# FFN input stage: the third early Strassen-style quad joins the early schedule, with its operands and split weights placed in different pools

A Trainium2 kernel in Tile, reviewed for correctness before it was run.

## The reference

~~~python
import jax, jax.numpy as jnp
from jax import lax
import numpy as np
D_MODEL = 1024
BATCH = 1
SEQ = 1024
DEPTH = 2
N_MIXERS = 2
D_TOK = 3 * D_MODEL // 4
D_MEM = D_MODEL - D_TOK
HG_EXPAND = 128
HG_HEADS = D_TOK // HG_EXPAND
HG_VDIM = D_TOK // HG_HEADS
HG_CHUNK = 64
GM_CHUNK = 128
GM_GROUPS = 6
GM_GDIM = D_TOK // GM_GROUPS
MEM_LEN = 256
MEM_HEADS = 4
MEM_HDIM = D_MEM // MEM_HEADS
D_FF = -(-8 * D_MODEL // (3 * 256)) * 256
N_A = (DEPTH + 1) // 2
N_B = DEPTH // 2
EPS = 1e-6
kernel_name = "hybrid_hgrn2_gmlp_memxattn"
def rmsnorm(x, g):
    xf = x.astype(jnp.float32)
    y = xf * lax.rsqrt(jnp.mean(xf * xf, axis=-1, keepdims=True) + EPS)
    return (y * g.astype(jnp.float32)).astype(x.dtype)
def hgrn2_mix(p, lb):
    B, S, _ = p.shape
    n = S // HG_CHUNK
    q, fz, iv, g = jnp.split(p.astype(jnp.float32), 4, axis=-1)
    lbf = lb.astype(jnp.float32)
    log_f = jnp.log(lbf + (1.0 - lbf) * jax.nn.sigmoid(fz))
    k = -jnp.expm1(log_f)
    def to_chunks(t, d):
        return t.reshape(B, n, HG_CHUNK, HG_HEADS, d).transpose(1, 0, 3, 2, 4)
    qc = to_chunks(q, HG_EXPAND)
    kc = to_chunks(k, HG_EXPAND)
    lc = to_chunks(log_f, HG_EXPAND)
    vc = to_chunks(iv, HG_VDIM)
    causal = jnp.tril(jnp.ones((HG_CHUNK, HG_CHUNK), dtype=bool))[None, None, :, :, None]
    def body(state, inp):
        qb, kb, vb, lg = inp
        b = jnp.cumsum(lg, axis=2)
        inter = jnp.einsum('bhtk,bhkv->bhtv', qb * jnp.exp(b), state)
        diff = b[:, :, :, None, :] - b[:, :, None, :, :]
        decay = jnp.where(causal, jnp.exp(jnp.minimum(diff, 0.0)), 0.0)
        scores = jnp.einsum('bhtk,bhsk,bhtsk->bhts', qb, kb, decay)
        intra = jnp.einsum('bhts,bhsv->bhtv', scores, vb)
        b_last = b[:, :, -1:, :]
        new_state = (jnp.exp(b_last[:, :, 0, :])[..., None] * state
                     + jnp.einsum('bhsk,bhsv->bhkv', kb * jnp.exp(b_last - b), vb))
        return new_state, inter + intra
    s0 = jnp.zeros((B, HG_HEADS, HG_EXPAND, HG_VDIM), jnp.float32)
    _, o = lax.scan(body, s0, (qc, kc, vc, lc))
    o = o.transpose(1, 0, 3, 2, 4).reshape(B, S, HG_HEADS, HG_VDIM)
    o = o * lax.rsqrt(jnp.mean(o * o, axis=-1, keepdims=True) + EPS)
    return o.reshape(B, S, D_TOK) * jax.nn.silu(g)
def gmlp_mix(p, ln_g, ln_b, ws, bs):
    B, S, _ = p.shape
    n = S // GM_CHUNK
    z = jax.nn.gelu(p.astype(jnp.float32), approximate=False)
    u, v = jnp.split(z, 2, axis=-1)
    mu = jnp.mean(v, axis=-1, keepdims=True)
    var = jnp.mean(jnp.square(v - mu), axis=-1, keepdims=True)
    v = (v - mu) * lax.rsqrt(var + EPS) * ln_g.astype(jnp.float32) + ln_b.astype(jnp.float32)
    v = v.reshape(B, n, GM_CHUNK, GM_GROUPS, GM_GDIM)
    w = ws.astype(jnp.float32) * jnp.tril(jnp.ones((GM_CHUNK, GM_CHUNK), jnp.float32))[None]
    sv = jnp.einsum('gts,bnsgc->bntgc', w, v) + bs.astype(jnp.float32).T[None, None, :, :, None]
    return u * sv.reshape(B, S, D_TOK)
def mem_attn(qm, mem, g, w_kv):
    B, S, _ = qm.shape
    m = rmsnorm(mem, g)
    kv = m @ w_kv
    k, v = jnp.split(kv, 2, axis=-1)
    k = k.reshape(B, MEM_LEN, MEM_HEADS, MEM_HDIM)
    v = v.reshape(B, MEM_LEN, MEM_HEADS, MEM_HDIM)
    q = qm.reshape(B, S, MEM_HEADS, MEM_HDIM)
    s = jnp.einsum('bshd,bmhd->bhsm', q, k).astype(jnp.float32) * (MEM_HDIM ** -0.5)
    pr = jax.nn.softmax(s, axis=-1)
    o = jnp.einsum('bhsm,bmhd->bshd', pr, v.astype(jnp.float32))
    return o.reshape(B, S, D_MEM)
def swiglu(h, w_in, w_out):
    a = h @ w_in
    gate, up = jnp.split(a, 2, axis=-1)
    return (jax.nn.silu(gate) * up) @ w_out
def setup_inputs(seed: int = 0) -> dict:
    key = jax.random.key(seed)
    ks = jax.random.split(key, 20)
    f32 = jnp.float32
    def nrm(k, shape, s):
        return jax.random.normal(k, shape, f32) * s
    return {
        "x": nrm(ks[0], (BATCH, SEQ, D_MODEL), 1.0),
        "mem": nrm(ks[1], (BATCH, MEM_LEN, D_MODEL), 1.0),
        "mix_norm": 1.0 + nrm(ks[2], (DEPTH, D_MODEL), 0.02),
        "mem_norm": 1.0 + nrm(ks[3], (DEPTH, D_MODEL), 0.02),
        "w_mem_kv": nrm(ks[4], (DEPTH, D_MODEL, 2 * D_MEM), D_MODEL ** -0.5),
        "w_out": nrm(ks[5], (DEPTH, D_TOK + D_MEM, D_MODEL), (D_TOK + D_MEM) ** -0.5),
        "hg_w_in": nrm(ks[6], (N_A, D_MODEL, 4 * D_TOK + D_MEM), D_MODEL ** -0.5),
        "hg_lb": nrm(ks[7], (DEPTH + 1, D_TOK), 0.5),
        "hg_onorm": 1.0 + nrm(ks[8], (N_A, D_TOK), 0.02),
        "gm_w_in": nrm(ks[9], (N_B, D_MODEL, 2 * D_TOK + D_MEM), D_MODEL ** -0.5),
        "gm_ln_g": 1.0 + nrm(ks[10], (N_B, D_TOK), 0.02),
        "gm_ln_b": nrm(ks[11], (N_B, D_TOK), 0.02),
        "gm_ws": nrm(ks[12], (N_B, GM_GROUPS, GM_CHUNK, GM_CHUNK), GM_CHUNK ** -0.5),
        "gm_bs": 1.0 + nrm(ks[13], (N_B, GM_GROUPS, GM_CHUNK), 0.02),
        "ffn_norm": 1.0 + nrm(ks[14], (DEPTH, D_MODEL), 0.02),
        "w_ffn_in": nrm(ks[15], (DEPTH, D_MODEL, 2 * D_FF), D_MODEL ** -0.5),
        "w_ffn_out": nrm(ks[16], (DEPTH, D_FF, D_MODEL), D_FF ** -0.5),
        "final_norm": 1.0 + nrm(ks[17], (D_MODEL,), 0.02),
    }
def reference(x, mem, mix_norm, mem_norm, w_mem_kv, w_out, hg_w_in, hg_lb, hg_onorm,
              gm_w_in, gm_ln_g, gm_ln_b, gm_ws, gm_bs, ffn_norm, w_ffn_in, w_ffn_out,
              final_norm):
    lb_all = jnp.cumsum(jax.nn.softmax(hg_lb.astype(jnp.float32), axis=0), axis=0)
    for i in range(DEPTH):
        h = rmsnorm(x, mix_norm[i])
        j = i // N_MIXERS
        if i % N_MIXERS == 0:
            p = h @ hg_w_in[j]
            tok = hgrn2_mix(p[..., :4 * D_TOK], lb_all[i]) * hg_onorm[j].astype(jnp.float32)
            qm = p[..., 4 * D_TOK:]
        else:
            p = h @ gm_w_in[j]
            tok = gmlp_mix(p[..., :2 * D_TOK], gm_ln_g[j], gm_ln_b[j], gm_ws[j], gm_bs[j])
            qm = p[..., 2 * D_TOK:]
        mo = mem_attn(qm, mem, mem_norm[i], w_mem_kv[i])
        heads = jnp.concatenate([tok, mo], axis=-1).astype(x.dtype)
        x = x + heads @ w_out[i]
        x = x + swiglu(rmsnorm(x, ffn_norm[i]), w_ffn_in[i], w_ffn_out[i])
    return rmsnorm(x, final_norm)
_first_inputs = setup_inputs
def setup_inputs(seed=0):
    import zlib
    import numpy as np
    out = dict(_first_inputs(seed))
    spreads = {}
    factors = {'mem_norm': 8.0,
     'hg_onorm': 5.107,
     'gm_ln_g': 8.0,
     'gm_ln_b': 8.0,
     'gm_bs': 6.528,
     'ffn_norm': 2.962,
     'final_norm': 2.87}
    for name, (base, spread) in spreads.items():
        noise = np.random.default_rng([zlib.crc32(name.encode()), seed]).standard_normal(out[name].shape)
        drawn = base * np.exp(spread * noise) if base else spread * noise
        out[name] = __import__('jax').numpy.asarray(drawn.astype(out[name].dtype))
    for name, factor in factors.items():
        out[name] = (out[name] * factor).astype(out[name].dtype)
    return out
_narrow_inputs = setup_inputs
def setup_inputs(seed=0):
    out = dict(_narrow_inputs(seed))
    wider = {'gm_ln_g': 8.31, 'gm_ln_b': 8.3, 'gm_bs': 6.9, 'final_norm': 3.23}
    for name, times in wider.items():
        mean = out[name].mean()
        out[name] = (mean + times * (out[name] - mean)).astype(out[name].dtype)
    return out
_drawn_inputs = setup_inputs
def setup_inputs(seed=0):
    import zlib
    import numpy as np
    out = dict(_drawn_inputs(seed))
    spreads = {}
    factors = {}
    for name, (base, spread) in spreads.items():
        noise = np.random.default_rng([zlib.crc32(name.encode()), seed]).standard_normal(out[name].shape)
        drawn = base * np.exp(spread * noise) if base else spread * noise
        out[name] = __import__('jax').numpy.asarray(drawn.astype(out[name].dtype))
    for name, factor in factors.items():
        out[name] = (out[name] * factor).astype(out[name].dtype)
    return out
~~~

## The kernel before

This version passed the check below.

Parts that the change does not touch are left out, as marked.

~~~python
from contextlib import ExitStack
import numpy as np
import concourse.bass as bass
import concourse.tile as tile
from concourse import mybir
from concourse._compat import with_exitstack
F32 = mybir.dt.float32
F32R = mybir.dt.float32r
U8 = mybir.dt.uint8
AF = mybir.ActivationFunctionType
ALU = mybir.AluOpType
AX = mybir.AxisListType
P = 128
D = 1024
S = 1024
HALF = 512
KB = D // P
D_TOK = 768
D_MEM = 256
HEADS = 6
M = 256
F_BLOCKS = 22
D_FF = F_BLOCKS * P
EPS = 1e-6
LEVELS = 7
MASKED = 5
MAIN_AHEAD = 2
LN_EXP_SET = 6
MEM_TAGS = [
# ... lines 30 to 32 left out
BESIDE = [
    [("head", 1), ("gate", 0)],
    [("head", 2), ("values", 1)],
    [("head", 3), ("gate", 1)],
    [("head", 4), ("values", 2)],
    [("head", 5), ("gate", 2)],
    [("gate", 3), ("gate", 4), ("gate", 5)],
]
ATT_STEPS = {1: 3, 3: 3, 5: 2, 6: 2, 7: 2}
MIX_STEPS = 15
AHEAD_STEP = 9
C_MIX, C_MEMN, C_FFN, C_FIN, C_ON, C_LNG, C_LNB, C_LB = 0, 16, 32, 48, 56, 62, 68, 74
N_COLS = 92
U_KV = [0, 4]
U_V0 = 8
U_HEAD = 14
U_QM = [32, 40]
U_V1 = 34
U_U = 42
U_WO = [48, 56]
U_FI = [64, 130]
U_FO = [108, 174]
N_UNITS = 196
@with_exitstack
def trunk(ctx: ExitStack, tc: tile.TileContext, xT, memT, wu, cols, wT, bs, ident_in, out):
    nc = tc.nc
    const = ctx.enter_context(tc.tile_pool(name="const", bufs=1))
    xp = ctx.enter_context(tc.tile_pool(name="xp", bufs=16))
    hp = ctx.enter_context(tc.tile_pool(name="hp", bufs=32))
    wp = ctx.enter_context(tc.tile_pool(name="wp", bufs=1))
    nrm = ctx.enter_context(tc.tile_pool(name="nrm", bufs=14))
    ps_mm = ctx.enter_context(tc.tile_pool(name="ps_mm", bufs=4, space=bass.MemoryType.PSUM))
    ps_sm = ctx.enter_context(tc.tile_pool(name="ps_sm", bufs=4, space=bass.MemoryType.PSUM))
    dram = ctx.enter_context(tc.tile_pool(name="dram", bufs=1, space=bass.MemoryType.DRAM))
    def mm_ps():
        return ps_mm.tile([P, HALF], F32, name="mm", tag="mm")
    def sm_ps():
        return ps_sm.tile([P, HALF], F32, name="sm", tag="sm")
    cl = const.tile([P, N_COLS], F32, name="cl")
    nc.sync.dma_start(out=cl, in_=cols)
    ones_d = const.tile([P, P], F32, name="ones_d")
    nc.vector.memset(ones_d, 1.0 / D)
    ones_v = const.tile([P, P], F32, name="ones_v")
    nc.vector.memset(ones_v, 1.0 / P)
    eps = const.tile([P, 1], F32, name="eps")
    nc.vector.memset(eps, EPS)
    gn = const.tile([P, C_LNG], F32, name="gn")
# ... lines 80 to 86 left out
    for h in range(HEADS):
        for kind, n in BESIDE[h]:
            order += {
                "head": [U_HEAD + 3 * n, U_HEAD + 3 * n + 1],
                "gate": [U_HEAD + 3 * n + 2],
                "values": [U_V0 + 2 * n, U_V0 + 2 * n + 1],
            }[kind]
# ... lines 94 to 106 left out
    def load_unit():
        u = order[state["n"]]
        state["n"] += 1
        if u not in raws:
            fetch_unit()
        raw = raws.pop(u)
        halves = [raw[:, i * HALF : (i + 1) * HALF] for i in range(2)]
        ready[u] = [elsewhere[u](x) if u in elsewhere else wsplit(x) for x in halves]
    def raw_tile():
        return wp.tile([P, 1024], F32, name="raw", tag="raw", bufs=3)
    def wsplit(src):
        hi = wp.tile([P, HALF], F32R, name="wh", tag="wh", bufs=9)
        nc.scalar.copy(hi, src)
        lo = wp.tile([P, HALF], F32R, name="wl", tag="wl", bufs=9)
        nc.vector.tensor_tensor(lo, src, hi.bitcast(F32), op=ALU.subtract)
        return hi, lo
    def wcut(w, at, n=P):
        return cut(w[at // HALF], slice(at % HALF, at % HALF + n))
    def unit(u):
        while u not in ready:
            load_unit()
        at = min(order.index(u) + MAIN_AHEAD, len(order) - 1)
        while state["n"] <= at and order[state["n"]] is not None:
            load_unit()
        return ready[u]
    def split(src, pool=hp, tag="h"):
        bufs = {"bufs": 24} if tag == "e" else {}
        hi = pool.tile([P, HALF], F32R, name="hi", tag=tag, **bufs)
        nc.scalar.copy(hi, src)
        lo = pool.tile([P, HALF], F32R, name="lo", tag=tag, **bufs)
        nc.vector.tensor_tensor(lo, src, hi.bitcast(F32), op=ALU.subtract)
        return hi, lo
    def mm3(ps, a, b, first, last):
        (ah, al), (bh, bl) = a, b
        nc.tensor.matmul(ps, ah, bh, start=first, stop=False)
        nc.tensor.matmul(ps, ah, bl, start=False, stop=False)
        nc.tensor.matmul(ps, al, bh, start=False, stop=last)
# ... lines 144 to 151 left out
    def fm_steps(u, acts, kbs=range(KB), bank=mm_ps):
# ... lines 153 to 155 left out
        for i, kb in enumerate(kbs):
            mm3(ps, wcut(w, kb * P), acts[kb], i == 0, i == len(kbs) - 1)
            yield ps
    def ntile(name):
        return nrm.tile([P, HALF], F32, name=name, tag="n")
# ... lines 161 to 164 left out
    class Sum:
        def __init__(self, adder=None, n=HALF, reload=True, pool=nrm, tag="n", bufs=None):
            self.acc, self.tails, self.adder, self.n, self.reload = None, [], adder or nc.gpsimd, n, reload
            self.count = 0
            self.at = (pool, {"tag": tag} if bufs is None else {"tag": tag, "bufs": bufs})
        def add(self, src, last=False):
            if self.acc is None:
                sq = nrm.tile([P, HALF], F32, name="acc", tag="n")[:, : self.n]
            else:
                sq = self.at[0].tile([P, HALF], F32, name="sq", **self.at[1])[:, : self.n]
            square = nc.scalar.activation(sq, src, AF.Square)
            self.square = square if self.reload else None
            if self.acc is None:
                self.acc = sq
            elif last:
# ... lines 180 to 183 left out
        def rstd(self):
            ps = sm_ps()[:, : self.n]
            parts = [self.acc] + self.tails
            for i, x in enumerate(parts):
                nc.tensor.matmul(ps, ones_d, x, start=i == 0, stop=i == len(parts) - 1)
            return rsqrt(ps, self.square, self.n)
        def rstd_t(self):
# ... lines 191 to 193 left out
            for t in range(nt):
                for i, x in enumerate(parts):
                    nc.tensor.matmul(
                        ps[:, t : t + 1], x[:, t * P : (t + 1) * P], ones_d[:, 0:1],
                        start=i == 0, stop=i == len(parts) - 1,
                    )
            return rsqrt(ps, None, nt)
# ... lines 201 to 204 left out
    def spread(r, nt):
        rb = nrm.tile([P, HALF], F32, name="rb", tag="n")[:, : nt * P]
# ... lines 207 to 211 left out
    def rsqrt(ps, after, n=HALF):
        r = nrm.tile([P, HALF], F32, name="r", tag="n")[:, :n]
        a = nrm.tile([P, HALF], F32, name="a", tag="n")[:, :n]
        if after is not None:
            with tc.issue_after(after.ins):
                load_log_tables()
# ... lines 218 to 226 left out
    def normed_split(xs, r, cols, place, **where):
        res, before = [], None
        for x, c in zip(xs, cols):
            hf = place()
            nc.vector.scalar_tensor_tensor(hf, x, gain(c), r, op0=ALU.mult, op1=ALU.mult)
            if before is not None:
                res.append((before, split(before, **where)))
            before = hf
        return res + [(before, split(before, **where))]
    load_log_tables()
    xin = [[], []]
    def load_x(half, kb):
        t = xp.tile([P, HALF], F32, name="xin", tag="x")
# ... lines 240 to 251 left out
    ident = const.tile([P, P], F32, name="ident")
# ... lines 253 to 256 left out
    acts = [None, None]
    sums = [Sum(nc.vector, reload=False), Sum(nc.vector, reload=False)]
    def gained(half):
        acts[half] = []
        for kb in range(KB):
            x = xin[half][kb]
            hi = hp.tile([P, HALF], F32R, name="hi", tag="h")
            nc.scalar.activation(hi, x, AF.Copy, scale=gain(C_MIX + kb))
            lo = hp.tile([P, HALF], F32R, name="lo", tag="h")
            nc.vector.scalar_tensor_tensor(lo, x, gain(C_MIX + kb), hi.bitcast(F32), op0=ALU.mult, op1=ALU.subtract)
            acts[half].append((hi, lo))
            sums[half].add(x)
    def norms_in(half):
        rt = const.tile([P, 4], F32, name=f"rt{half}")
        nc.vector.tensor_copy(rt, sums[half].rstd_t())
        r = ntile("r")
        nc.scalar.copy(r, spread(rt, 4))
        return r, rt
    gained(0)
    def together(*chains):
        chains = list(chains)
        while chains:
            chains = [c for c in chains if next(c, chains) is not chains]
    kTs = [None, None]
    def attention(layer, pool, qm, b, half, into):
        both = [[], []]
        q, k = split(qm, nrm, "n"), kTs[layer]
        yield
        for tp in range(2):
# ... lines 286 to 296 left out
            for j, ps in enumerate(pss):
                st = pool.tile([P, 8], F32, name="st", tag="st", bufs=4)
                nc.vector.tensor_reduce(st[:, 0:2], ps.rearrange("p (i m) -> p i m", i=2), axis=AX.X, op=ALU.max)
                nc.vector.tensor_scalar(st[:, 2:4], st[:, 0:2], -0.125, None, op0=ALU.mult)
                pr = pool.tile([P, 2, M], F32, name="pr", tag="pr", bufs=4)
# ... lines 302 to 312 left out
        for mb in range(2):
            for j in range(2):
# ... lines 315 to 319 left out
                pts = ntile("pts") if mb else pool.tile([P, HALF], F32, name="pts", tag="pts", bufs=2)
# ... lines 321 to 324 left out
        for mb in range(2):
            for j in range(2):
                nc.tensor.matmul(
                    po[j * 64 : j * 64 + 64, :], vm[layer][:, mb, b * P + j * 64 : b * P + j * 64 + 64], turned[2 * mb + j],
                    start=(mb == 0), stop=(mb == 1),
                )
        yield
        o = xp.tile([P, HALF], F32, name="mo", tag="x")
        nc.scalar.copy(o, po)
        into[half][6 + b] = o
    def out_proj(layer, ex, heads, x_old, k_order):
        hs = [[None] * KB, [None] * KB]
        for half in range(2):
            for kb in k_order:
                hs[half][kb] = split(heads[half][kb])
        xn = [[None] * KB, [None] * KB]
        sums = [Sum(), Sum()]
        LAG, EARLY = 5, 3
        for d in (2, 3):
            elsewhere[U_WO[layer] + d] = lambda x: split(x, ex, "e")
        seq = [(i, 0) for i in range(LAG)]
        for i in range(KB):
            seq.append((i, 1))
            if i + LAG < KB:
                seq.append((i + LAG, 0))
        a_last = seq.index((KB - 1, 0))
        EARLY_AT = a_last - 2
        for n, (d, half) in enumerate(seq):
            t = xp.tile([P, HALF], F32, name="xn", tag="x")
            tc.keep_in_program_order(nc.sync.dma_start(out=t, in_=x_old[d, half]))
            ps = fm_unit(U_WO[layer] + d, hs[half], k_order)
            nc.vector.tensor_tensor(t, ps, t, op=ALU.add)
            xn[half][d] = t
            sums[half].add(t)
            if n == EARLY_AT:
                quads = [Quad(layer, i, ex) for i in range(EARLY)]
                for name in "12":
                    for q in quads:
                        q.weights(name)
                for q in quads[:2]:
                    q.early_sums()
            if n == a_last:
                ra = sums[0].rstd()
        first = normed_split(
            xn[0], ra, [C_FFN + layer * KB + kb for kb in range(KB)],
            lambda: ex.tile([P, HALF], F32, name="hfa", tag="e", bufs=24),
        )
        return xn, first, sums[1], quads
    class Quad:
        def __init__(self, layer, n, early=None):
            u1 = U_FI[layer] + n // 2 * 4 + n % 2
            r1 = raw_tile()
            nc.sync.dma_start(out=r1, in_=wu[u1])
            self.early = early
            if early is not None and n < 2:
                r2 = [early.tile([P, HALF], F32, name="r2", tag="e", bufs=24) for _ in range(2)]
                for i in range(2):
                    nc.sync.dma_start(out=r2[i], in_=wu[u1 + 2][:, i * HALF : (i + 1) * HALF])
                self.a = {"21": r2[0], "22": r2[1]}
            else:
                self.a = {}
            self.a["11"], self.a["12"] = r1[:, :HALF], r1[:, HALF:]
            self.u2, self.w = u1 + 2, {}
        def second(self):
            r2 = raw_tile()
            nc.sync.dma_start(out=r2, in_=wu[self.u2])
            self.a["21"], self.a["22"] = r2[:, :HALF], r2[:, HALF:]
        def early_sums(self):
            a = self.a
            self.weights("4")
            nc.vector.tensor_tensor(a["22"], a["21"], a["22"], op=ALU.add)
            nc.vector.tensor_tensor(a["21"], a["11"], a["21"], op=ALU.subtract)
            nc.vector.tensor_tensor(a["11"], a["22"], a["11"], op=ALU.subtract)
            nc.vector.tensor_tensor(a["12"], a["12"], a["11"], op=ALU.subtract)
            a["5"], a["7"], a["6"], a["3"] = a["22"], a["21"], a["11"], a["12"]
        def sums(self):
            a = self.a
            a["7"] = ntile("s3")
            nc.vector.tensor_tensor(a["7"], a["11"], a["21"], op=ALU.subtract)
            nc.vector.tensor_tensor(a["21"], a["21"], a["22"], op=ALU.add)
            nc.vector.tensor_tensor(a["11"], a["21"], a["11"], op=ALU.subtract)
            nc.vector.tensor_tensor(a["12"], a["12"], a["11"], op=ALU.subtract)
            a["5"], a["6"], a["3"] = a["21"], a["11"], a["12"]
        def weights(self, names):
            for name in names:
                src = self.a[{"1": "11", "2": "12", "4": "22"}.get(name, name)]
                self.w[name] = split(src, self.early, "e") if self.early is not None and name in "12" else wsplit(src)
        def product(self, name, ps, acts, start=False):
            for i in range(4):
                (ah, al), (bh, bl) = cut(self.w[name], slice(i * P, (i + 1) * P)), acts[i]
                for k, (a, b) in enumerate(((ah, bh), (ah, bl), (al, bh))):
                    nc.tensor.matmul(
                        ps, a, b, start=start and i == 0 and k == 0, stop=i == 3 and k == 2, skip_group_check=True
                    )
        def head(self, acts):
            self.head1(acts)
            self.head2(acts)
        def head1(self, acts):
            self.b = mm_ps()
            self.product("1", self.b, acts["1"], True)
            self.c11 = ntile("c11")
            nc.scalar.copy(self.c11, self.b)
        def head2(self, acts, bank=mm_ps):
            a = bank()
            self.product("2", a, acts["2"], True)
            nc.vector.tensor_tensor(self.c11, a, self.c11, op=ALU.add)
        def step(self, name, acts, early=False):
            if name == "3":
                if early:
                    self.c = sm_ps()
                self.product("3", self.c, acts, early)
                if early:
                    self.p = ntile("c22")
                    nc.scalar.copy(self.p, self.c)
                else:
                    nc.vector.tensor_tensor(self.u, self.c, self.u, op=ALU.add)
            elif name == "5":
                if not early:
                    self.c = sm_ps()
                self.product("5", self.c, acts, not early)
                if early:
                    nc.vector.tensor_tensor(self.p, self.c, self.p, op=ALU.subtract)
                else:
                    self.p = ntile("c22")
                    nc.scalar.copy(self.p, self.c)
            elif name == "6":
                self.product("6", self.b, acts)
                self.u = ntile("c12")
                if early:
                    nc.scalar.copy(self.u, self.b)
                    nc.vector.tensor_tensor(self.u, self.c, self.u, op=ALU.add)
# ... lines 456 to 462 left out
    def ffn_in(layer, ex, xn, first, rest, quads, hd):
        col = C_FFN + layer * KB
        t = {"1": [first[i][1] for i in range(4)], "2": [first[4 + i][1] for i in range(4)]}
        def normed_b(kb):
            hf = ntile("hfb")
            nc.vector.scalar_tensor_tensor(hf, xn[1][kb], gain(col + kb), r, op0=ALU.mult, op1=ALU.mult)
            return hf
        def ready_b(name):
            if name == "3":
                b22 = [normed_b(4 + i) for i in range(4)]
                t["b22"] = b22
                t["3"] = [split(x) for x in b22]
            elif name == "5":
                t["b12"] = [normed_b(i) for i in range(4)]
                for i in range(4):
                    nc.vector.tensor_tensor(first[i][0], t["b12"][i], first[i][0], op=ALU.subtract)
                t["5"] = [split(first[i][0]) for i in range(4)]
            elif name == "6":
                for i in range(4):
                    nc.vector.tensor_tensor(first[i][0], t["b22"][i], first[i][0], op=ALU.subtract)
                t["6"] = [split(first[i][0], ex, "e") for i in range(4)]
            elif name == "7":
                for i in range(4):
                    nc.vector.tensor_tensor(t["b12"][i], t["b22"][i], t["b12"][i], op=ALU.subtract)
                t["7"] = [split(t["b12"][i], ex, "e") for i in range(4)]
            else:
                t["4"] = []
                for i in range(4):
                    d = ntile("t4")
                    nc.gpsimd.tensor_tensor(d, first[4 + i][0], first[i][0], op=ALU.subtract)
                    t["4"].append(d)
                t["4"] = [split(x, ex, "e") for x in t["4"]]
        def finish(n, q, gate):
            f = n // 2 * 2
            if gate is None:
                q.c21 = ntile("c21")
                for src, dst in ((q.b, q.c21), (q.c11, q.c11), (q.u, q.u), (q.p, q.p)):
                    nc.scalar.activation(dst, src, AF.Silu)
                return
            places = ((q.b, gate.c21, f + 1, 0), (q.c11, gate.c11, f, 0), (q.u, gate.u, f, 1), (q.p, gate.p, f + 1, 1))
            for src, g, block, half in places:
                nc.vector.tensor_tensor(g, src, g, op=ALU.mult)
                nc.sync.dma_start(out=hd[block, half], in_=g)
        early = quads[:2]
        for i, q in enumerate(quads):
            q.head1(t)
            if i == 1:
                r = rest.rstd()
        for i, q in enumerate(quads):
            q.head2(t, (mm_ps, sm_ps)[i % 2])
        ahead = iter("35674")
        for _ in range(2):
            name = next(ahead)
            for q in early:
                q.weights(name)
        following = iter("35674")
        ready_b(next(following))
        for name in "35674":
            if name != "4":
                ready_b(next(following))
            if name == "6":
                for q in quads[2:]:
                    q.second()
                    q.early_sums()
            for q in early:
                q.step(name, t[name], True)
            then = next(ahead, "4")
            if then != "4":
                for q in early:
                    q.weights(then)
        finish(0, early[0], None)
        finish(1, early[1], early[0])
        gate = None
        for n in range(2, F_BLOCKS):
            if n < len(quads):
                q = quads[n]
                q.weights("6573")
            else:
                q = Quad(layer, n)
                q.second()
                q.weights("12")
                q.sums()
                q.weights("65734")
                q.head(t)
            for name in "65734":
                q.step(name, t[name])
            finish(n, q, gate)
            gate = q if n % 2 == 0 else None
    def ffn_out(layer, ex, xn, hd, done):
        FH = F_BLOCKS // 2
        LOADS, OPS, CUT = 6, 2, 4
        one, two = slice(0, HALF), slice(HALF, 2 * HALF)
        u0 = U_FO[layer]
        s, t, b12, b22, b21 = ({} for _ in range(5))
        raw, w, h = {}, {}, {}
        sub = lambda o, a, b: nc.vector.tensor_tensor(o, a, b, op=ALU.subtract)
        def hidden(f, half, pool):
            x = pool.tile([P, HALF], F32, name="hid", **({"tag": "h"} if pool is hp else {"tag": "e", "bufs": 24}))
            nc.sync.dma_start(out=x, in_=hd[f, half])
            return x
        def rows(units, cols):
            x = raw_tile().rearrange("p (u c) -> p u c", c=HALF)
            for i, u in enumerate(units):
                nc.sync.dma_start(out=x[:, i], in_=wu[u0 + u][:, cols])
            return [x[:, i] for i in range(len(units))]
        def in_pairs(p, f, cols):
            if f % 2 == 0:
# ... lines 570 to 572 left out
        def load(p, f):
            if p == "1":
                s[f] = hp.tile([P, HALF], F32, name="s", tag="h")
# ... lines 576 to 590 left out
        def operands(p, f):
# ... lines 592 to 610 left out
            else:
                a, b = raw.pop((p, f)), b21[f]
                if p == "4":
                    sub(b, b, t[f])
            w[p, f], h[p, f] = wsplit(a), split(b)
        steps = [(p, f) for p in "1563724" for f in range(FH)]
        sums = [Sum(), Sum(reload=layer == 0)]
        block = {"1": (0, 1), "5": (1, 0), "6": (0, 0), "3": (0, 0), "7": (1, 0), "2": (0, 1), "4": (1, 1)}
        def product(p, f, d, start, sl=slice(0, HALF)):
            (ah, al), (bh, bl) = cut(w[p, f], slice(d * P, (d + 1) * P)), cut(h[p, f], sl)
            for k, (a, b) in enumerate(((ah, bh), (ah, bl), (al, bh))):
                nc.tensor.matmul(
                    banks[d][:, sl], a, b, start=start and f == 0 and k == 0, stop=f == FH - 1 and k == 2,
                    skip_group_check=True,
                )
        def add(p, d, total, sl=slice(0, HALF), last=False):
            db, half = block[p]
            x = xn[half][4 * db + d][:, sl]
            nc.vector.tensor_tensor(x, banks[d][:, sl], x, op=ALU.add)
            if total is not None:
                total.add(x, last)
        for i in range(LOADS):
# ... lines 633 to 635 left out
        for n, (p, f) in enumerate(steps):
            if n + LOADS < len(steps):
                load(*steps[n + LOADS])
            if n + OPS < len(steps):
                operands(*steps[n + OPS])
            if p == "4" and f in (FH - 4, FH - 2) and layer == 0:
                if order[state["n"]] is None:
                    state["n"], state["fetched"] = state["n"] + 1, state["fetched"] + 1
                load_unit()
            if f == 0:
# ... lines 646 to 650 left out
                banks = x_banks if p in "1674" else y_banks
            if layer == 1 and p == "4" and f >= CUT:
                if f == FH - 1:
                    for _ in chain:
                        pass
                    for sl in (slice(0, 256), slice(256, HALF)):
                        total = sums[1].piece(sl)
                        for d in range(4):
                            for g in range(CUT, FH):
# ... lines 660 to 666 left out
            if f == FH - 1:
                for d in range(4):
                    add(p, d, sums[block[p][1]] if p in "3724" else None)
                if p == "2":
                    chain = done(0, sums[0].rstd(), slice(0, HALF))
            if p == "4" and f > 1:
                next(chain, None)
        def second_half():
            for _ in done(1, sums[1].rstd(), slice(0, HALF)):
                pass
        return second_half
    lb = const.tile([P, HEADS], F32, name="lb")
    oml = const.tile([P, HEADS], F32, name="oml")
    lt = const.tile([P, 24], F32, name="lt")
# ... lines 681 to 684 left out
    for i in range(3):
        nc.vector.tensor_tensor(le[:, i], l3[:, i], lt[:, :6], op=ALU.subtract)
    nc.scalar.activation(lt[:, 6:24], lt[:, 6:24], AF.Exp)
    nc.vector.tensor_tensor(lt[:, :6], le[:, 0], le[:, 1], op=ALU.add)
# ... lines 689 to 693 left out
    with tc.tile_pool(name="m0", bufs=1) as mp:
        vt = {}
        def v_steps(pair, halves=(0, 1)):
            ws = [unit(U_V0 + 2 * pair), unit(U_V0 + 2 * pair + 1)]
            for half in halves:
                tiles = [xp.tile([P, HALF], F32, name="v", tag="x") for _ in range(2)]
# ... lines 700 to 719 left out
        def memory(layer):
            mh = []
            for i in range(4):
                pair = []
                where = MEM_TAGS[layer][i]
                for tag, bufs in where:
                    n = 2 * HALF // len(where)
                    t = (nrm if tag == "n" else mp).tile([P, n], F32R, name="mh", tag=tag, bufs=bufs)
                    pair += [t[:, j : j + HALF] for j in range(0, n, HALF)]
                for j in range(2):
                    sl, g = slice(j * M, (j + 1) * M), gain(C_MEMN + layer * KB + 2 * i + j)
                    nc.scalar.activation(pair[0][:, sl], mt[i][:, sl], AF.Copy, scale=g)
                    nc.vector.scalar_tensor_tensor(
                        pair[1][:, sl], mt[i][:, sl], g, pair[0][:, sl].bitcast(F32), op0=ALU.mult, op1=ALU.subtract
                    )
                mh.append(pair)
# ... lines 736 to 738 left out
        for half in range(2):
# ... lines 740 to 743 left out
            for b in range(2):
                t = xp.tile([P, HALF], F32, name="qm", tag="x")
                nc.vector.tensor_tensor(t, pss[b], r, op=ALU.mult)
                qm[b, half] = t
            if half == 0:
# ... lines 749 to 752 left out
                for i in range(4):
                    t = xp.tile([P, HALF], F32, name="memt", tag="x")
# ... lines 755 to 766 left out
        mrt = const.tile([P, 2], F32, name="mrt")
# ... lines 768 to 771 left out
        kvs = dram.tile([2, P, 2, M], F32, name="kvs")
        for layer in range(2):
            mh = mhs[layer]
            if layer == 0:
                mhs[1] = memory(1)
            def macts(kb, c0, n):
                return cut(mh[kb // 2], slice((kb % 2) * M + c0, (kb % 2) * M + c0 + n))
            kt, v = (mp.tile([P, 2, M], F32, name=n, **({} if layer == 0 else {"tag": "pr", "bufs": 4})) for n in ("kt", "vm"))
            for b in range(2):
                w = unit(U_KV[layer] + b)
                ps = mm_ps()
                for kb in range(KB):
                    mm3(ps[:, :M], wcut(w, kb * P), macts(kb, 0, M), kb == 0, kb == KB - 1)
                nc.vector.tensor_tensor(kt[:, b, :], ps[:, :M], mr, op=ALU.mult)
            ws = [unit(U_KV[layer] + 2), unit(U_KV[layer] + 3)]
            for b in range(2):
                ps = mm_ps()
# ... lines 789 to 795 left out
            vm.append(v)
            if layer == 1:
                nc.sync.dma_start(out=kvs[0], in_=kt)
                nc.sync.dma_start(out=kvs[1], in_=v)
        mk = mp.tile([P, MASKED, 8, 32], U8, name="mk")
        for l in range(MASKED):
            n = 1 << l
            t = ntile("mkf")[:, :64]
            v = t.rearrange("p (b n) -> p b n", n=n)
            tc.keep_in_program_order(nc.gpsimd.memset(t, 1.0))
            for base, step, sgn in ((0, -2 * n, 1), (n - 1, 2 * n, -1)):
                nc.gpsimd.affine_select(
                    out=v, in_=v, pattern=[[step, 64 // n], [0, n]], compare_op=ALU.is_ge, fill=0.0,
                    base=base, channel_multiplier=sgn,
                )
            for u in range(2):
                rows = slice(64 * u, 64 * u + 64)
                nc.gpsimd.tensor_copy(
                    mk[rows, l], t[rows, 32 * u : 32 * u + 32].unsqueeze(1).broadcast_to([64, 8, 32])
                )
        id64 = mp.tile([P, 64], F32, name="id64")
        nc.vector.tensor_tensor(id64, ident[:, :64], ident[:, 64:], op=ALU.add)
        sc = mp.tile([P, 8, P], F32, name="sc")
        nc.gpsimd.memset(sc, 0.0)
        kTs[0] = split(kT[0].rearrange("p b m -> p (b m)"), nrm, "n")
        pre = {}
        def head_steps(h):
            f = mp.tile([P, S], F32, name="f", tag="f", bufs=2)
            q = mp.tile([P, S], F32, name="q", tag="q", bufs=2)
# ... lines 825 to 852 left out
        def gated(h, half):
            if (h, half) in gates and heads[half][h] is not None:
                o = heads[half][h]
                nc.vector.tensor_tensor(o, o, gates.pop((h, half)), op=ALU.mult)
        NC = S // P
        def head_mix(h):
            f, q = pre[h]
            k = mp.tile([P, S], F32, name="k", tag="k", bufs=1)
            nc.vector.tensor_scalar(k, f, -1.0, 1.0, op0=ALU.mult, op1=ALU.add)
            scd = mp.tile([P, NC, 64], F32, name="scd", tag="scd", bufs=1)
# ... lines 863 to 887 left out
            for l in range(LEVELS):
                n = 1 << l
                ps = sm_ps()
                if l < LEVELS - 1:
# ... lines 892 to 903 left out
                    else:
# ... lines 905 to 909 left out
                        for at in (0, 64):
                            nc.gpsimd.tensor_copy(sc[at : at + 64, :, at : at + 64], scd[at : at + 64])
                else:
                    for c in range(NC):
# ... lines 914 to 925 left out
                if l in (0, LEVELS - 1):
                    new = mp.tile([P, nb], F32, name=f"tot{l}", tag=f"tot{l}", bufs=1 if l == 0 else 2)
# ... lines 928 to 942 left out
            def updates(half):
# ... lines 944 to 949 left out
                for c in range(4):
                    cs, n = slice(c * P, (c + 1) * P), 4 * half + c
                    before.append(s)
                    new = mp.tile([P, P], F32, name="s", tag="s", bufs=5)
                    if s is None:
                        nc.vector.tensor_copy(new, pu[:, cs])
                    else:
                        nc.vector.scalar_tensor_tensor(new, s, tot[:, n : n + 1], pu[:, cs], op0=ALU.mult, op1=ALU.add)
                    s = new
            def outputs(half):
                v, po = vt[h, half], sm_ps()
                for c in range(4):
                    cs, n = slice(c * P, (c + 1) * P), 4 * half + c
                    if before[n] is not None:
                        nc.tensor.matmul(po[:, cs], before[n], qd[:, n * P : (n + 1) * P], start=True, stop=False)
                    nc.tensor.matmul(po[:, cs], v[:, cs], sc[:, n], start=before[n] is None, stop=True)
                sq = nrm.tile([P, HALF], F32, name="sq", tag="n")
                pos[half] = po, sq, nc.scalar.activation(sq, po, AF.Square)
# ... lines 968 to 986 left out
        def all_beside(h):
            for kind, n in BESIDE[h]:
                yield from {"head": head_steps, "gate": gate_steps, "values": v_steps}[kind](n)
        for _ in head_steps(0):
            pass
        costs = {"head": 2 * 4 * KB, "gate": 2 * 2 * KB, "values": 8 * KB}
        with tc.manual_schedule(engines={mybir.EngineType.PE}):
            atts = [attention(0, mp, qm[h // 2, h % 2], h // 2, h % 2, heads) for h in range(4)]
            next(atts[0])
            for h in range(HEADS):
# ... lines 997 to 1000 left out
                for step in range(MIX_STEPS):
                    if step == AHEAD_STEP and h + 1 < 4:
                        next(atts[h + 1])
                    while spent < per_step * (step + 1):
                        cost = next(beside, None)
                        if cost is None:
                            break
                        spent += cost
# ... lines 1009 to 1014 left out
    xs = dram.tile([KB, 2, P, HALF], F32, name="xs")
    hd = [dram.tile([F_BLOCKS, 2, P, HALF], F32, name=f"hd{i}") for i in range(2)]
    with tc.tile_pool(name="e0", bufs=1) as ex:
        xn, first, rest, quads = out_proj(0, ex, heads, xT, [6, 7, 0, 1, 2, 3, 4, 5])
        ffn_in(0, ex, xn, first, rest, quads, hd[0])
        nxt = [None, None]
        def to_layer1(half, r, sl):
# ... lines 1022 to 1030 left out
    with tc.tile_pool(name="m1", bufs=1) as mp:
        for k, part in enumerate((kT, vm)):
            part[1] = mp.tile([P, 2, M], F32, name=f"kv{k}")
            nc.sync.dma_start(out=part[1], in_=kvs[k])
        kTs[1] = split(kT[1].rearrange("p b m -> p (b m)"), nrm, "n")
        vz = [[mp.tile([P, D_TOK], F32, name="vz", tag="vz", bufs=8) for _ in range(4)] for _ in range(2)]
        bn = nrm.tile([P, HALF], F32, name="bn", tag="n")[:, :144].rearrange("p (t c s) -> p t c s", c=3, s=6)
# ... lines 1038 to 1051 left out
        wt = mp.tile([P, HEADS, P], F32, name="wt")
        nc.sync.dma_start(out=wt, in_=wT)
        tri = nrm.tile([P, HALF], F32, name="tri", tag="n")[:, :P]
        nc.gpsimd.memset(tri, 1.0)
        nc.gpsimd.affine_select(
            out=tri, in_=tri, pattern=[[1, P]], compare_op=ALU.is_ge, fill=0.0, base=0, channel_multiplier=-1
        )
        nc.vector.tensor_tensor(wt, wt, tri.unsqueeze(1).broadcast_to([P, HEADS, P]), op=ALU.mult)
        bg = mp.tile([P, HEADS, P], F32, name="bg")
        nc.sync.dma_start(out=bg.rearrange("p g t -> p (g t)"), in_=bs.partition_broadcast(P))
        lb128 = mp.tile([P, HEADS], F32, name="lb128")
# ... lines 1063 to 1072 left out
        for b in range(2):
            for half in range(2):
                ps = fm_unit(U_QM[1] + b, acts[half])
                t = xp.tile([P, HALF], F32, name="qm", tag="x")
                nc.scalar.copy(t, ps)
                qm[b, half] = t
        mv = mp.tile([P, 8, 2], F32, name="mv")
        for t in range(8):
            nc.vector.bn_aggr(mv[:, t, :], bn[:, t].rearrange("p c s -> p (c s)"))
        va = mp.tile([P, 8], F32, name="va")
        vr = mp.tile([P, 8], F32, name="vr")
# ... lines 1084 to 1091 left out
        for half in range(2):
            for t in range(4):
                n = half * 4 + t
                nc.vector.tensor_scalar(
                    vz[half][t], vz[half][t], mv[:, n, 0:1], vr[:, n : n + 1], op0=ALU.subtract, op1=ALU.mult
                )
            for g in range(HEADS):
# ... lines 1099 to 1104 left out
                o = xp.tile([P, HALF], F32, name="sv", tag="x")
# ... lines 1106 to 1111 left out
        def u_units():
            for g in range(HEADS):
                for half in range(2):
                    ps = fm_unit(U_U + g, acts[half])
                    u = nrm.tile([P, HALF], F32, name="sq", tag="n")
# ... lines 1117 to 1130 left out
    with tc.tile_pool(name="e1", bufs=1) as ex:
        xn, first, rest, quads = out_proj(1, ex, heads, xs, [6, 7, 0, 1, 2, 3, 4, 5])
        ffn_in(1, ex, xn, first, rest, quads, hd[1])
        def final(half, r, sl):
            for d in range(KB):
                o = xn[half][d][:, sl]
                if half == 0:
                    nc.scalar.activation(o, o, AF.Copy, scale=gain(C_FIN + d))
                    nc.gpsimd.tensor_tensor(o, o, r, op=ALU.mult)
                else:
                    nc.vector.scalar_tensor_tensor(o, o, gain(C_FIN + d), r, op0=ALU.mult, op1=ALU.mult)
# ... lines 1142 to 1190 left out
def kernel(**inputs):
# ... lines 1192 to 1195 left out
    for name, a in _pack(inputs).items():
        a = np.ascontiguousarray(a)
        arrays[f"in_{name}_dram"] = a
        args.append(nc.dram_tensor(f"in_{name}_dram", a.shape, mybir.dt.from_np(a.dtype), kind="ExternalInput").ap())
    args.append(nc.dram_tensor("out_0_dram", (KB, 2, P, HALF), F32, kind="ExternalOutput").ap())
# ... lines 1201 to 1206 left out
~~~

## The change

The first three weight quads of the FFN input product now all follow the early order 3, 5, 6, 7, 4, so the tensor engine has three products to run on each activation combination as it becomes ready. The third quad loads its second weight unit into the `e` slots up front, like the first two. To keep the `e` and `wh`/`wl` rings balanced, a per-quad table `apart` says which split weights live in `e` and which go through `wsplit`. The differences for operand 4 move from GpSimd to the vector engine, and the later loop handles only quads from the fourth on.

~~~diff
--- before.py
+++ after.py
@@ -360,9 +360,9 @@
                 quads = [Quad(layer, i, ex) for i in range(EARLY)]
                 for name in "12":
                     for q in quads:
                         q.weights(name)
-                for q in quads[:2]:
+                for q in quads:
                     q.early_sums()
             if n == a_last:
                 ra = sums[0].rstd()
         first = normed_split(
@@ -375,9 +375,10 @@
             u1 = U_FI[layer] + n // 2 * 4 + n % 2
             r1 = raw_tile()
             nc.sync.dma_start(out=r1, in_=wu[u1])
             self.early = early
-            if early is not None and n < 2:
+            self.apart = "" if early is None else ("124", "12", "")[n]
+            if early is not None:
                 r2 = [early.tile([P, HALF], F32, name="r2", tag="e", bufs=24) for _ in range(2)]
                 for i in range(2):
                     nc.sync.dma_start(out=r2[i], in_=wu[u1 + 2][:, i * HALF : (i + 1) * HALF])
                 self.a = {"21": r2[0], "22": r2[1]}
@@ -407,9 +408,9 @@
             a["5"], a["6"], a["3"] = a["21"], a["11"], a["12"]
         def weights(self, names):
             for name in names:
                 src = self.a[{"1": "11", "2": "12", "4": "22"}.get(name, name)]
-                self.w[name] = split(src, self.early, "e") if self.early is not None and name in "12" else wsplit(src)
+                self.w[name] = split(src, self.early, "e") if name in self.apart else wsplit(src)
         def product(self, name, ps, acts, start=False):
             for i in range(4):
                 (ah, al), (bh, bl) = cut(self.w[name], slice(i * P, (i + 1) * P)), acts[i]
                 for k, (a, b) in enumerate(((ah, bh), (ah, bl), (al, bh))):
@@ -488,9 +489,9 @@
             else:
                 t["4"] = []
                 for i in range(4):
                     d = ntile("t4")
-                    nc.gpsimd.tensor_tensor(d, first[4 + i][0], first[i][0], op=ALU.subtract)
+                    nc.vector.tensor_tensor(d, first[4 + i][0], first[i][0], op=ALU.subtract)
                     t["4"].append(d)
                 t["4"] = [split(x, ex, "e") for x in t["4"]]
         def finish(n, q, gate):
             f = n // 2 * 2
@@ -502,9 +503,9 @@
             places = ((q.b, gate.c21, f + 1, 0), (q.c11, gate.c11, f, 0), (q.u, gate.u, f, 1), (q.p, gate.p, f + 1, 1))
             for src, g, block, half in places:
                 nc.vector.tensor_tensor(g, src, g, op=ALU.mult)
                 nc.sync.dma_start(out=hd[block, half], in_=g)
-        early = quads[:2]
+        early = quads
         for i, q in enumerate(quads):
             q.head1(t)
             if i == 1:
                 r = rest.rstd()
@@ -519,32 +520,25 @@
         ready_b(next(following))
         for name in "35674":
             if name != "4":
                 ready_b(next(following))
-            if name == "6":
-                for q in quads[2:]:
-                    q.second()
-                    q.early_sums()
             for q in early:
                 q.step(name, t[name], True)
             then = next(ahead, "4")
             if then != "4":
                 for q in early:
                     q.weights(then)
         finish(0, early[0], None)
         finish(1, early[1], early[0])
-        gate = None
-        for n in range(2, F_BLOCKS):
-            if n < len(quads):
-                q = quads[n]
-                q.weights("6573")
-            else:
-                q = Quad(layer, n)
-                q.second()
-                q.weights("12")
-                q.sums()
-                q.weights("65734")
-                q.head(t)
+        finish(2, early[2], None)
+        gate = early[2]
+        for n in range(len(quads), F_BLOCKS):
+            q = Quad(layer, n)
+            q.second()
+            q.weights("12")
+            q.sums()
+            q.weights("65734")
+            q.head(t)
             for name in "65734":
                 q.step(name, t[name])
             finish(n, q, gate)
             gate = q if n % 2 == 0 else None
~~~

## The check

The check is the build for the chip, then a run in the instruction-level simulator with its race detector on. The run must end, and the outputs must be finite and agree with the reference within bounds. The ways it can end:

A. it passes
B. a data race: two accesses to the same memory (SBUF, PSUM or DRAM) that nothing orders, a PSUM bank conflict among them
C. a semaphore race: a wait that different increments can meet, or an increment or clear that is not ordered with a wait and can change what the wait sees
D. deadlock or hang: instructions wait on each other for ever, whether the build finds the cycle, the simulator stops, or the run times out
E. NaN or inf turns up in an output or on the way
F. wrong values: finite, but they differ from the reference by more than the check allows
G. a read of memory that was never written or still holds another tile's data, or an access out of bounds
H. the build refuses the kernel: no space, an operand or instruction that the hardware rules do not allow, or a check of the builder such as low-precision accumulation
I. the chip stops the program with an error

## The review, before the run

The risk is slot lifetime. `e` has 24 slots, `h` 32, `n` 14, `wh`/`wl` 9 each, `raw` 3, and each PSUM pool 4 banks.

**`e` in `out_proj`.** The output-projection units d=2 and d=3 take 8 slots. Three quads with `r2` take 6. `apart` gives quad 0 the names "124" (6 tiles) and quad 1 "12" (4 tiles). The sum is 24, so this point fits. After (3,1) the 8 projection slots are free, and the 8 `hfa` tiles take them.

**`e` in `ffn_in`.** After `head1` and `head2`, weights 1 and 2 of quads 0 and 1 return 8 slots, and `t["6"]` takes them. The live set is then at most `hfa` 8, `r2` 6, quad 0's weight 4 (2 tiles) and `t["6"]` 8, again 24.

Weights 5 and 7 read the last of `r2` and free 6 slots. `t["7"]` needs 8, so its last split waits for an `hfa` pair. That pair can be freed: the `t4` differences write to `n`, where c11 ×3, p ×3, u ×3, one leftover `b12` and four `t4` make 14 of 14.

**The doubtful place: `t["4"] = [split(x, ex, "e") for x in t["4"]]`.** With `hfa` gone, the live set is `t["6"]` 8, `t["7"]` 8 and quad 0's weight 4 at 2, which is 18. Six slots remain and `t["4"]` needs 8.
- `t["6"]` and `t["7"]` cannot leave. Every quad from 3 to 21 reads them through `q.step(name, t[name])`.
- Weight 4 of quad 0 was written to `e` by `early_sums` (`self.weights("4")`, with "4" in `"124"`). Its only reader is the product in step "4", the last step.
- That product loops `for i in range(4)` over `acts[i]`, so it needs `t["4"][3]`, the pair that has no slot.

The split waits for the weight to be released, and the weight waits for the product that reads the split. The stage needs 26 slots at once and has 24, and no reordering removes the cycle. The old version sent weight 4 through `wsplit` and needed exactly 8+8+8 = 24 here. `h` offers no relief: `t["1"]`, `t["2"]`, `t["3"]` and `t["5"]` fill its 32 slots.

**`wh`/`wl`.** At `EARLY_AT`, units 4 to 7 hold 8 of 9. Quad 2's 1, 2 and 4 and quad 1's 4 need four slots. One is free and the rest come from (4,1) and (5,1), which wait for none of them. In `ffn_in` the two weight 4s plus 3 and 5 for three quads make 8, or 10 while quad 2's 1 and 2 live. The heads then free those. Safe.

**`raw`.** Three `r1` tiles fill the three slots. They are released by the splits of 3 and 6, before quad 3 asks. Safe.

**`n` at step 3.** c11 ×3, b22 ×4, b12 ×4 and p ×3 make exactly 14. `r` is released by the `b12` writes, which come earlier. Tight but safe.

**PSUM.** Three `b` banks and one head-2 bank fill `ps_mm`. Three `c` banks and one transient fill `ps_sm`. Safe.

**Values.** `early_sums` forms the same four combinations as `sums`. `finish(2, early[2], None)` creates `c21`, and `gate = early[2]` then pairs with quad 3 under the same `f`. Moving the `t4` subtraction to the vector engine keeps operands and order. Nothing new is read before it is written.

**Races.** No manual semaphore is touched. Tile tracks the in-place sums against the weight 4 split that reads `a["22"]` first.

Least trust: quad 0's "4" in `apart`, against the 24 slots that `t["6"]`, `t["7"]` and `t["4"]` fill by themselves. Tile reports a slot cycle while building, so the simulator should not be reached.

A 4%, B 1%, C 0.5%, D 91%, E 0.5%, F 1%, G 0.5%, H 1%, I 0.5%.

Forecast: D

## The result

The version deadlocked.

~~~text
DeadlockException: Deadlock detected!
Tile raw_6066 (needed by I-6067, InstDMACopy from kernel.py::391) is waiting for a slot of tag 'raw' (without tag= or offset=, a tile's tag is its name) of pool 'wp' (bufs=3); all of that tag's slots are held by raw_5923, raw_5925, raw_6064.
Tile s_8575 (needed by I-8576, InstDMACopy from kernel.py::570) is waiting for a slot of tag 'h' of pool 'hp' (bufs=32); all of that tag's slots are held by hi_5395, hi_5401, hi_5407, hi_5413, hi_5419, hi_5425, hi_5431, hi_5435, hi_5569, hi_5573, hi_5577, hi_5581, hi_5597, hi_5601, hi_5605, hi_5609, lo_5397, lo_5403, lo_5409, lo_5415, lo_5421, lo_5427, lo_5433, lo_5437, lo_5571, lo_5575, lo_5579, lo_5583, lo_5599, lo_5603, lo_5607, lo_5611.
Tile hi_5826 (needed by I-5827, InstTensorCopy from kernel.py::135) is waiting for a slot of tag 'e' of pool 'e0' (bufs=24); all of that tag's slots are held by hi_5139, hi_5674, hi_5678, hi_5682, hi_5686, hi_5745, hi_5749, hi_5753, hi_5757, hi_5814, hi_5818, hi_5822, lo_5141, lo_5676, lo_5680, lo_5684, lo_5688, lo_5747, lo_5751, lo_5755, lo_5759, lo_5816, lo_5820, lo_5824.
Tile mm_5975 (needed by I-5976, InstMatmult from kernel.py::417) is waiting for a slot of tag 'mm' (without tag= or offset=, a tile's tag is its name) of pool 'ps_mm' (bufs=4); all of that tag's slots are held by mm_5439, mm_5454, mm_5480, mm_5960.
If the tiles on a line above must be live at the same time, raise bufs= for their tag or give some of them another tag.
  line 1195, in kernel: with tile.TileContext(nc) as tc:
~~~

## The repair

A later version passed the same check. Against the failing version:

~~~diff
--- before.py
+++ after.py
@@ -370,19 +370,19 @@
             lambda: ex.tile([P, HALF], F32, name="hfa", tag="e", bufs=24),
         )
         return xn, first, sums[1], quads
     class Quad:
         def __init__(self, layer, n, early=None):
             u1 = U_FI[layer] + n // 2 * 4 + n % 2
             r1 = raw_tile()
             nc.sync.dma_start(out=r1, in_=wu[u1])
             self.early = early
-            self.apart = "" if early is None else ("124", "12", "")[n]
+            self.apart = "" if early is None else ("12", "12", "")[n]
             if early is not None:
                 r2 = [early.tile([P, HALF], F32, name="r2", tag="e", bufs=24) for _ in range(2)]
                 for i in range(2):
                     nc.sync.dma_start(out=r2[i], in_=wu[u1 + 2][:, i * HALF : (i + 1) * HALF])
                 self.a = {"21": r2[0], "22": r2[1]}
             else:
                 self.a = {}
             self.a["11"], self.a["12"] = r1[:, :HALF], r1[:, HALF:]
             self.u2, self.w = u1 + 2, {}
~~~

## Why

**The fault.** The change builds quad 0 with `self.apart = "" if early is None else ("124", "12", "")[n]`. The edited line in `weights` then reads `split(src, self.early, "e") if name in self.apart else wsplit(src)`. So quad 0's weight 4 is written as a hi/lo pair into tag `e`, which has 24 slots. It is written at the start of `early_sums`, in `out_proj`'s early work. Apart from the split itself, its only reader is quad 0's product in step "4", the last of `"35674"`.

**Code order.**
1. `early_sums` writes quad 0's weight 4: 2 slots of `e`.
2. `ready_b("6")` and `ready_b("7")` write `t["6"]` and `t["7"]`: 8 slots each. They stay live, because every later quad reads them through `q.step(name, t[name])`.
3. In trip "7", `ready_b("4")` runs `t["4"] = [split(x, ex, "e") for x in t["4"]]`. This needs 8 slots.
4. In trip "4", quad 0's product reads weight 4 and all four pairs of `t["4"]`.

The holder in item 1 is freed by item 4, and item 4 waits for item 3. Item 3 has 24 − 2 − 8 − 8 = 6 slots, enough for three pairs. The fourth waits for ever. The demand is 26 against 24.

**The message agrees slot by slot.** A split uses four numbers: hi tile, copy, lo tile, subtract.
- `hi_5674` to `lo_5688` are the four pairs of `t["6"]`.
- `hi_5745` to `lo_5759` are `t["7"]`.
- `hi_5814` to `lo_5824` are three pairs of `t["4"]`.
- The waiter `hi_5826` is the fourth pair's hi, needed by the copy at line 135 in `split`.
- `hi_5139` and `lo_5141` are one older pair. By elimination this is quad 0's weight 4, since weights 1 and 2 are read in the heads and the projection pairs in `out_proj`. No `hfa` or `r2` tile is left in the list.

**The other lines lie later in code order.**
- `mm_5439` and `mm_5454` are 15 numbers apart: one bank, 12 matmuls, the `c11` tile and its copy. They are the `b` banks of quads 0 and 1, and `mm_5480` is quad 2's. All three are freed only after `finish`, which follows step "4".
- `mm_5960` and `mm_5975` are again 15 apart, so they are quad 3's `b` and head-2 bank. Quad 3 is the first quad that needs a second bank beside the three.
- `raw_6066` is needed at line 391, the load in `second`. It belongs to quad 4, after quad 3's `raw_5923` and `raw_5925`.
- The 32 `h` slots hold `t["1"]`, `t["2"]`, `t["3"]` and `t["5"]`, all still due for later quads. `s_8575` is wanted by `ffn_out`.

**The repair.** The only changed line turns `"124"` into `"12"`. Quad 0's weight 4 now goes through `wsplit` into `wh` and `wl`, and `t["6"]`, `t["7"]` and `t["4"]` fill exactly 24 slots. This cures the fault, because the two-slot excess is gone. `wh` and `wl` can carry it: three weight 4s plus weights 3 and 5 of three quads make 9 of 9 once the heads have released theirs. The later version passed.

The rest of the original change is kept in the passing version: three early quads, `r2` in `e` for all three, the `t4` subtraction on the vector engine, and `gate = early[2]`. None of it caused the fault.

**Not settled.** The message does not say which pending reader keeps `raw_5923` and `raw_5925`. Raising `bufs` of `e` to 26 would also meet the count, at 4 KiB more per partition. Whether that space exists is not shown (not run).

## On a chip

The build stops, so no program reaches a chip. The objection is not mere caution: by the code's own counts the step needs 26 slots of a 24-slot tag. Hand-written waits with the same order would never be met, and the Trainium skill's "Debugging Trainium Hangs" names unsatisfiable dependencies as a cause of a hang.

## The review in hindsight

The forecast was right, and so was the cause. The deciding step was to list what is live in `e` when `t["4"]` is split: "the live set is `t["6"]` 8, `t["7"]` 8 and quad 0's weight 4 at 2, which is 18. Six slots remain and `t["4"]` needs 8." The message shows those 18 tiles, three placed pairs of `t["4"]`, and the fourth waiting.

Two further steps made it a proof rather than a suspicion. The review showed that `t["6"]` and `t["7"]` cannot leave, because later quads read them. It also showed that the product holding weight 4 needs `t["4"][3]`.

The earlier tight place, where the last split of `t["7"]` must wait for an `hfa` pair, was judged passable. The message agrees: all of `t["7"]` is placed and no `hfa` tile remains. No real flaw stands out. The `raw`, `mm` and `h` lines of the message were not foreseen, but they come later in code order and did not bear on the verdict.

## What to carry to other kernels

When a change moves a tile into another tag to balance two rings, count the live tiles of the receiving tag at every later peak up to that tile's last reader. Here the move fitted exactly where it was made (24 of 24 in `out_proj`) and failed much later, where the old code already used all 24 slots. Look above all for a long-held operand whose only reader also needs the tiles that are waiting for its slot. In a message with several waiters, put them in code order and start from the earliest.
